# A change to a kernel

A Trainium2 kernel in raw Bass. Each change is traced through the code before it is run; then its result is given, and at the end why.

## The inputs

From the reference program:

~~~python
D_MODEL = 1024
BATCH = 1
SEQ = 1024
DEPTH = 1
DEC_BATCH = 8
DEC_SEQ = 8
PAST_LEN = 2048
PAGE_SIZE = 128
HEAD_DIM = 64
N_ATT_HEADS = 12
ATT_WIDTH = N_ATT_HEADS * HEAD_DIM
CONV_WIDTH = D_MODEL - ATT_WIDTH
MIX_WIDTH = ATT_WIDTH + CONV_WIDTH
CONV_K = 31
DILATED_BRANCHES = ((128, 1), (512, 4), (2048, 16))
MAX_WINDOW = 2048
N_BUCKETS = 32
MAX_EXACT = N_BUCKETS // 2
MAX_DISTANCE = 2048
N_MEM = 256
X_HEADS = 4
X_HEAD_DIM = D_MODEL // X_HEADS
D_FF = -(-(8 * D_MODEL) // (3 * 256)) * 256
EPS = 1e-6
ATT_SCALE = HEAD_DIM ** -0.5
X_SCALE = X_HEAD_DIM ** -0.5
kernel_name = 'hybrid_dilated_conformer_decoder_step'
_drawn_inputs = setup_inputs
def setup_inputs(seed: int = 0) -> dict:
    key = jax.random.key(seed)
    ks = jax.random.split(key, 32)
    f32 = jnp.float32
    buf_len = min(MAX_WINDOW, PAST_LEN)
    def nrm(k, shape, scale=1.0):
        return jax.random.normal(k, shape, f32) * scale
    def gain(k, shape):
        return 1.0 + 0.05 * jax.random.normal(k, shape, f32)
    return {
        'x_prompt': nrm(ks[0], (BATCH, SEQ, D_MODEL)),
        'x_sample': nrm(ks[1], (DEC_BATCH, DEC_SEQ, D_MODEL)),
        'mem_prompt': nrm(ks[2], (BATCH, N_MEM, D_MODEL)),
        'cache_win_k': nrm(ks[3], (DEPTH, DEC_BATCH, buf_len, N_ATT_HEADS, HEAD_DIM)),
        'cache_win_v': nrm(ks[4], (DEPTH, DEC_BATCH, buf_len, N_ATT_HEADS, HEAD_DIM)),
        'cache_conv': nrm(ks[5], (DEPTH, DEC_BATCH, CONV_K - 1, CONV_WIDTH), 0.5),
        'cache_mem_k': nrm(ks[6], (DEPTH, DEC_BATCH, N_MEM, X_HEADS, X_HEAD_DIM)),
        'cache_mem_v': nrm(ks[7], (DEPTH, DEC_BATCH, N_MEM, X_HEADS, X_HEAD_DIM)),
        'rpb_table': nrm(ks[8], (N_BUCKETS, N_ATT_HEADS), 0.5),
        'norm_mix_g': gain(ks[9], (DEPTH, D_MODEL)),
        'w_in': nrm(ks[10], (DEPTH, D_MODEL, 3 * ATT_WIDTH + 2 * CONV_WIDTH), D_MODEL ** -0.5),
        'conv_w': nrm(ks[11], (DEPTH, CONV_K, CONV_WIDTH), CONV_K ** -0.5),
        'conv_b': nrm(ks[12], (DEPTH, CONV_WIDTH), 0.02),
        'conv_ln_g': gain(ks[13], (DEPTH, CONV_WIDTH)),
        'conv_ln_b': nrm(ks[14], (DEPTH, CONV_WIDTH), 0.02),
        'w_out': nrm(ks[15], (DEPTH, MIX_WIDTH, D_MODEL), MIX_WIDTH ** -0.5),
        'norm_x_g': gain(ks[16], (DEPTH, D_MODEL)),
        'norm_mem_g': gain(ks[17], (DEPTH, D_MODEL)),
        'w_xq': nrm(ks[18], (DEPTH, D_MODEL, X_HEADS * X_HEAD_DIM), D_MODEL ** -0.5),
        'w_xk': nrm(ks[19], (DEPTH, D_MODEL, X_HEADS * X_HEAD_DIM), D_MODEL ** -0.5),
        'w_xv': nrm(ks[20], (DEPTH, D_MODEL, X_HEADS * X_HEAD_DIM), D_MODEL ** -0.5),
        'w_xo': nrm(ks[21], (DEPTH, X_HEADS * X_HEAD_DIM, D_MODEL), (X_HEADS * X_HEAD_DIM) ** -0.5),
        'norm_ffn_g': gain(ks[22], (DEPTH, D_MODEL)),
        'w_ffn_gate': nrm(ks[23], (DEPTH, D_MODEL, D_FF), D_MODEL ** -0.5),
        'w_ffn_up': nrm(ks[24], (DEPTH, D_MODEL, D_FF), D_MODEL ** -0.5),
        'w_ffn_down': nrm(ks[25], (DEPTH, D_FF, D_MODEL), D_FF ** -0.5),
        'norm_final_g': gain(ks[26], (D_MODEL,)),
    }
def setup_inputs(seed=0):
    import zlib
    import numpy as np
    out = dict(_drawn_inputs(seed))
    spreads = {}
    factors = {'conv_b': 4.631, 'conv_ln_g': 2.787, 'conv_ln_b': 8.0, 'norm_x_g': 8.0}
    for name, (base, spread) in spreads.items():
        noise = np.random.default_rng([zlib.crc32(name.encode()), seed]).standard_normal(out[name].shape)
        drawn = base * np.exp(spread * noise) if base else spread * noise
        out[name] = __import__('jax').numpy.asarray(drawn.astype(out[name].dtype))
    for name, factor in factors.items():
        out[name] = (out[name] * factor).astype(out[name].dtype)
    return out
~~~

## The kernel

This version passes the check below. Parts that the changes do not touch are left out, as marked.

~~~python
import math
from contextlib import ExitStack
import numpy as np
import concourse.bass as bass
from concourse import mybir
F32 = mybir.dt.float32
F32R = mybir.dt.float32r
ALU = mybir.AluOpType
ACT = mybir.ActivationFunctionType
AX = mybir.AxisListType
P = 128
D = 1024
KC = D // P
TP = 1024
NB, NI = 8, 8
TS = NB * NI
T = TP + TS
# ... lines 18 to 22 left out
AW = HD * NH
CW = D - AW
PAIRS = NH // 2
TAPS, HIST = 31, 30
BUF = 2048
# ... lines 28 to 37 left out
FAR, NEAR = 6, 4
KT = FAR + NEAR
# ... lines 40 to 50 left out
def layer_step(nc, A):
    ctx = ExitStack()
    with ctx:
# ... lines 54 to 72 left out
        vs_nat = sb("vs_nat", [P, AW], where=s_new)
# ... lines 74 to 79 left out
        x_work = sb("x_work", [P, 4, D], where=s0)
        g_mix = sb("g_mix", [P, D], where=s0)
# ... lines 82 to 90 left out
        squares_of_x = work[:, 0:D]
        x_all = xT[:, :, :].rearrange("p k t -> p (k t)")
        x_nat = [x_all[:, t * D:(t + 1) * D] for t in range(QT)] + [work[:, 2 * T:2 * T + D]]
# ... lines 94 to 116 left out
        p_T = sb("p_T", [P, 20 * P], where=s2)
        kt01 = sb("kt01", [P, 4, 512], where=s2)
        kt2 = sb("kt2", [P, 4, 256], where=s2)
        vn = sb("vn", [P, 2, KT, 2 * P], where=s2)
        srow = sb("srow", [P, KT * P + TS], where=s2)
        d_row = sb("d_row", [P, KT * P], where=s2)
        d_new = sb("d_new", [P, 4, TS], where=s2)
        pT_s = sb("pT_s", [P, KT + 1, P], where=s2)
        o_sb = sb("o_sb", [P, P], where=s2)
        smax = sb("smax", [P, 2, 4], where=s2)
        nmax = sb("nmax", [P, 2, 2], where=s2)
        rsum = sb("rsum", [P, 2, 2], where=s2)
        rinv_p = sb("rinv_p", [P, 2, 2], where=s2)
        rrec = sb("rrec", [P, 2, P], where=s2)
        smx = sb("smx", [P, 8], where=s2)
        snm = sb("snm", [P, 1], where=s2)
        srs = sb("srs", [P, 1], where=s2)
        srr = sb("srr", [P, 1], where=s2)
        gap = sb("gap", [P, GAP], where=s2)
        strip = [sb(f"strip{i}", [P, STRIP], where=s2) for i in range(2)]
        d_strip = sb("d_strip", [P, BUF + NI], where=s2)
# ... lines 138 to 151 stand in the diff
        s3m = ExitStack()
        mk_T = sb("mk_T", [P, KC, NM], where=s3m)
        mv_nat = sb("mv_nat", [P, 2, D], where=s3m)
        def norm_tools(where, tag):
            return dict(sq=[sb(f"sq{i}{tag}", [P, T], where=where) for i in range(2)],
                        acc=sb(f"acc{tag}", [P, T], where=where),
                        diag=sb(f"diag{tag}", [P, 9, P], where=where),
                        rms=sb(f"nrms{tag}", [P, 9], where=where),
                        rinv=sb(f"nrinv{tag}", [P, 9], where=where))
        s3a = ExitStack()
        m_hi = sb("m_hi", [P, KC, NM], F32R, s3a)
        m_lo = sb("m_lo", [P, KC, NM], F32R, s3a)
        m_v = [sb(f"m_v{i}", [P, NM], where=s3a) for i in range(2)]
        mk_nat = sb("mk_nat", [P, 2, D], where=s3a)
        factor_x = sb("factor_x", [P, T], where=s3a)
        s3b = ExitStack()
        qx_s = sb("qx_s", [P, KC, TS], where=s3b)
        qx = sb("qx", [P, KC, TP], where=s3b)
        s3b.close()
        s3n = ExitStack()
        tools_x = norm_tools(s3n, "x")
        m_stat = sb("m_stat", [P, 6], where=s3n)
# ... lines 174 to 179 stand in the diff
        xmx = sb("xmx", [P, 2], where=s3c)
        xm = sb("xm", [P, 2], where=s3c)
        xrs = sb("xrs", [P, 2], where=s3c)
        xrr = sb("xrr", [P, 2], where=s3c)
        ckt = [sb(f"ckt{i}", [P, 512], where=s3c) for i in range(2)]
        cq_pad = [sb(f"cq_pad{i}", [P, 320], where=s3c) for i in range(2)]
        cs = [sb(f"cs{i}", [P, NM], where=s3c) for i in range(2)]
        cp_T = [sb(f"cp_T{i}", [P, 2, P], where=s3c) for i in range(2)]
        c_out = [sb(f"c_out{i}", [P, D], where=s3c) for i in range(2)]
        c_stat = sb("c_stat", [P, 2, 4], where=s3c)
        s3c.close()
        c_kv = [qx[:, 2 * i:2 * i + 2, :] for i in range(4)]
        s3m.close()
        s4 = ExitStack()
        tools_f = norm_tools(s4, "f")
        act_hi = sb("act_hi", [P, 2, T], F32R, s4)
        act_lo = sb("act_lo", [P, 2, T], F32R, s4)
        gated = sb("gated", [P, 2, T], where=s4)
        f_th = sb("f_th", [P, T], where=s4)
        f_in = sb("f_in", [P, T], where=s4)
# ... lines 200 to 203 left out
        y_nat = [sb(f"y_nat{i}", [P, D], where=s5) for i in range(QT + 1)]
        s5.close()
        N_OUT = FIRST_QKV + 3 * PAIRS
        M_TILES = [("O", 0), ("O", 1), ("O", 2), ("M", 0), ("O", 3), ("M", 1), ("O", 4), ("M", 2), ("O", 5), ("M", 3),
                   ("O", 6), ("M", 4), ("O", 7), ("M", 5), ("M", 6), ("Q", 0), ("M", 7), ("Q", 1), ("M", 8), ("M", 9),
# ... lines 209 to 263 left out
        vn_in = sem("vn_in")
# ... lines 265 to 270 left out
        t_full = [sem(f"t_full{i}") for i in range(3)]
        t_free = [sem(f"t_free{i}") for i in range(3)]
        st_ready = sem("st_ready")
        sr_done = sem("sr_done")
# ... lines 275 to 296 left out
        m_step = sem("m_step")
# ... lines 298 to 375 left out
        STEPS, UNITS = 4 * PAIRS, 2 * PAIRS
# ... lines 377 to 383 left out
            return slice(0, (a + 1) * P) if s == 0 else slice((a + 1) * P, 9 * P)
        FILL = {}
        def number(kind, at, count):
            for i in range(count):
                FILL[kind, at, i] = len(FILL)
        for d in range(STEPS):
            u, second = divmod(d, 2)
            if d:
                number("P", d - 1, 5)
            if second:
                number("K2", u, 2)
                if u:
                    number("OS", u - 1, 1)
                number("O", d - 1, 1)
                if u:
                    number("OT", u - 1, 1)
            else:
                number("K0", u, 4)
                if u:
                    number("PS", u - 1, 3)
                number("K1", u, 4)
# ... lines 405 to 412 stand in the diff
        KEY_DMAS = (6, 6, 2)
        VALUE_DMAS = 10
        def member(u, g):
            return 2 * (u // 4) + g // 2, 2 * (u % 4) + g % 2
        def member_columns(g):
            return slice(P * (g // 2), P * (g // 2) + P)
        NEW_TILES = ((0, 4), (4, 8), (8, 11))
        block = ctx.enter_context(nc.Block())
        @block.sync
        def _(sp_):
            def hold(s, value):
                sp_.wait_ge(s, value)
                sp_.sem_inc(tick, 1)
            def load_w(n, src):
                slot, use = weight_turn(n)
                if n >= 2:
                    sp_.wait_ge(w_ready[slot], use - 1)
                sp_.dma_start(w_raw[slot][:, :].rearrange("p (k c) -> p k c", c=P), src)\
                   .then_inc(w_loaded[slot], 16)
            def w_cols(w, c0):
# ... lines 433 to 478 left out
            cv_rows = A["cache_win_v"].rearrange("b t c -> (b t) c")
            kept = [(cache, A[name].rearrange("b t c -> (b t) c"))
                    for cache, name in ((ck_rows, "out_sk"), (cv_rows, "out_sv"))]
# ... lines 482 to 509 left out
            def load_sample_strip(p):
                for g in range(4):
                    for hh in range(2):
                        row, head = 32 * g + NI * hh, 2 * member(4 * p, g)[0] + hh
                        sp_.dma_start(d_strip[row:row + NI, :],
                                      bass.AP(tensor=A["g_scratch"].tensor, offset=head * GL + ZERO - 7,
                                              ap=[[1, NI], [1, BUF + NI]])).then_inc(d_loaded, 16)
            def load_far(rows, into, u, f0, f1, arrived):
                p, e = divmod(u, 4)
                cols = slice(2 * p * P, (2 * p + 2) * P)
                for b in range(2):
                    row0 = (2 * e + b) * BUF
                    groups = rows[row0:row0 + NEAR0, cols].rearrange("(g r) c -> g r c", r=16)
                    sp_.dma_start(into[0:96, b, 0:f1 - f0, :], groups[:, f0:f1, :]).then_inc(arrived, 16)
                groups = rows[2 * e * BUF:(2 * e + 2) * BUF, cols].rearrange("(b g r) c -> g b r c", b=2, r=16)
                for f in range(f0, f1):
                    g0 = 32 * (f // 2)
                    sp_.dma_start(into[96:P, :, f - f0, :], groups[g0:g0 + 32, :, 6 + f % 2, :]).then_inc(arrived, 16)
            def near_tiles(src, u, b, t0, t1):
                p, e = divmod(u, 4)
                row0 = (2 * e + b) * BUF + NEAR0
                return src[row0 + t0 * P:row0 + t1 * P, 2 * p * P:(2 * p + 2) * P]\
                    .rearrange("(t p) c -> p t c", p=P)
            def load_keys(u, j):
                buf, arrived = kb[(3 * u + j) % 2], kn_in[(3 * u + j) % 2]
                if j < 2:
                    load_far(ck_rows, buf, u, 4 * j, 4 + 2 * j, arrived)
                if j:
                    for b in range(2):
# ... lines 539 to 545 stand in the diff
                f = FILL[f"K{j}", u, 1 if j == 2 else 3]
                sp_.wait_ge(t_full[f % 3], f // 3 + 1)
            def load_x_again(t):
                rows, src = (P, x_p[t * P:(t + 1) * P, :]) if t < QT else (TS, x_s)
                sp_.dma_start(x_again[t][0:rows, :], src).then_inc(x_loaded[t // 3], 16)
            def load_m(i):
                kind, j = M_TILES[i]
                slot, use = m_place(kind, j)
                if slot < 2 or use > 1:
                    sp_.wait_ge(w_ready[slot], use - 1)
                name, c = {"O": ("w_out", j), "Q": ("w_xq", j), "M": (("w_xk", "w_xv")[j % 2], j // 2)}[kind]
                sp_.dma_start(w_raw[slot][:, :].rearrange("p (k c) -> p k c", c=P), w_cols(A[name], c * P))\
                   .then_inc(w_loaded[slot], 16)
            store_v(4)
            sp_.wait_ge(ln_step, 22)
            load_strips(0)
            sp_.wait_ge(d_made, 1)
            load_sample_strip(0)
            store_k(5)
            sp_.wait_ge(k_out, 96)
            load_keys(0, 0)
# ... lines 567 to 572 left out
            for b in range(NB):
                sp_.dma_start(A["out_sk"][b, BUF - NI:BUF, :], ks_nat[b * NI:(b + 1) * NI, :]).then_inc(stored, 16)
                sp_.dma_start(A["out_sv"][b, BUF - NI:BUF, :], vs_nat[b * NI:(b + 1) * NI, :]).then_inc(stored, 16)
            for u in range(UNITS):
                keys_turned(u, 0)
                load_keys(u, 2)
                if u < UNITS - 1:
                    keys_turned(u, 1)
                    load_keys(u + 1, 0)
                    if u % 4 == 3:
                        sp_.wait_ge(d_made, u // 4 + 2)
                        sp_.wait_ge(dn_made, u // 4 + 1)
                        load_sample_strip(u // 4 + 1)
                    keys_turned(u, 2)
                    load_keys(u + 1, 1)
                    if u % 2:
                        sp_.wait_ge(sc_free, 12 * (u + 1))
                        load_strips(u // 2 + 1)
                if u:
                    f = FILL["OS", u - 1, 0]
                    sp_.wait_ge(t_full[f % 3], f // 3 + 1)
                    load_values(u)
# ... lines 595 to 604 stand in the diff
            keys_turned(UNITS - 1, 2)
            load_x_again(4)
            load_x_again(5)
            sp_.wait_ge(sc_free, 6 * STEPS)
            load_x_again(6)
            load_x_again(7)
# ... lines 611 to 619 stand in the diff
            def load_w_at(n, i, per, src):
                slot, use = weight_turn(n, i, per)
                hold(w_ready[slot], use - 1)
                sp_.dma_start(w_raw[slot][:, :].rearrange("p (k c) -> p k c", c=P), src)\
                   .then_inc(w_loaded[slot], 16)
            sp_.wait_ge(m_kv_done, 2 * KC)
            sp_.dma_start(A["out_mk"].rearrange("(t p) c -> p t c", p=P), mk_nat[:, :, :]).then_inc(mk_out, 16)
            sp_.dma_start(A["out_mv"].rearrange("(t p) c -> p t c", p=P), mv_nat[:, :, :]).then_inc(stored, 16)
            for c in range(2):
                load_w(N_XO + c, w_cols(A["w_xo"], c * P))
            for n in range(2 * NB):
                name, b = (("cache_mem_k", n) if n < NB else ("cache_mem_v", n - NB))
                if n < 4:
                    sp_.wait_ge(xs_ready, QT * (n + 1))
                elif n < NB + 4:
                    sp_.wait_ge(ct_turned[1], 2 * (n - 3))
                else:
                    sp_.wait_ge(co_ready, 2 * (n - NB - 3))
                sp_.dma_start(c_kv[n % 4][:, :, :], A[name][b, :, :].rearrange("(t p) c -> p t c", p=P))\
                   .then_inc(c_in[n % 4], 16)
            with sp_.Fori(1, KC // 2) as i:
# ... lines 641 to 683 left out
        def _(pool):
# ... lines 685 to 708 left out
            def bias_rows(p):
                pool.wait_ge(d_loaded, 128 * (p + 1))
                if p:
                    pool.wait_ge(sr_done, 12 * p)
                far = d_row[:, 0:FAR * P].rearrange("p (f n) -> p f n", n=P)
                groups = d_strip[:, BUF + NI - 1:BUF + NI - 1 - NEAR0:-1].rearrange("p (g r) -> p r g", r=16)
                pool.tensor_copy(far[:, :, 0:96], groups[:, 0:FAR, :])
                for q in range(3):
                    pool.tensor_copy(far[:, 2 * q:2 * q + 2, 96:P], groups[:, 6:8, 32 * q:32 * q + 32])
                pool.tensor_copy(d_row[:, FAR * P:KT * P], d_strip[:, 7 + NEAR * P:7:-1]).then_inc(d_made, 1)
            def spread_sums(d):
                if d:
                    f = FILL["P", d - 1, 4]
                    pool.wait_ge(t_full[f % 3], f // 3 + 1)
# ... lines 723 to 728 left out
            for d in range(STEPS):
# ... lines 730 to 732 left out
            def split_m(i):
# ... lines 734 to 737 left out
                else:
                    f = FILL["OS", UNITS - 1, 0]
                    pool.wait_ge(t_full[f % 3], f // 3 + 1)
# ... lines 741 to 751 left out
        def _(pe):
# ... lines 753 to 860 left out
            def fill(kind, at, i=0):
                f = FILL[kind, at, i]
                if f >= 3:
                    pe.wait_ge(t_free[f % 3], f // 3)
                return bank[4 + f % 3], t_full[f % 3]
            def emptied(kind, at, count):
                for i in range(max(0, count - 3), count):
                    f = FILL[kind, at, i]
                    pe.wait_ge(t_free[f % 3], f // 3 + 1)
            def turn_keys(u, j):
# ... lines 871 to 873 left out
                for i in range(2 if j == 2 else 4):
                    out, full = fill(f"K{j}", u, i)
                    for k in range(4):
                        g, t = (i, k) if j < 2 else (2 * i + k // 2, k % 2)
                        last = pe.transpose(out[:, k * P:(k + 1) * P], kb[q % 2][:, g % 2, t, member_columns(g)],
                                            ident[:, :])
                    last.then_inc(full, 1)
            def sample_scores(u, j):
                emptied(f"K{j}", u, 2 if j == 2 else 4)
                if 3 * u + j:
                    pe.wait_ge(sr_done, 3 * u + j)
                else:
                    pe.wait_ge(kv_done, 36)
                for g in range(4):
                    c, b = member(u, g)
                    keys = kt2[:, g, :] if j == 2 else kt01[:, g, :]
                    last = pe.matmul(bank[7][32 * g:32 * g + 32, 0:256 if j == 2 else 512], q_blk[:, c, b, :], keys,
# ... lines 891 to 897 left out
                last.then_inc(st_ready, 1)
# ... lines 899 to 920 left out
                    last.then_inc(full, 1)
            def values(d):
                c, a = divmod(d, 4)
                emptied("P", d, 5)
                out, full = fill("O", d)
                for s, qb in enumerate((a, 7 - a)):
                    for k in range(qb + 1):
                        for h in range(2):
                            at = 9 * h + (a + 1) * s + k
                            last = pe.matmul(out[HD * h:HD * h + HD, s * P:(s + 1) * P],
                                             v_nat[c][:, k, HD * h:HD * h + HD], p_T[:, at * P:(at + 1) * P],
                                             start=k == 0, stop=k == qb)
                last.then_inc(full, 1)
            def turn_sample_p(u):
                pe.wait_ge(sx_done, u + 1)
                for i, (t0, t1) in enumerate(NEW_TILES):
                    out, full = fill("PS", u, i)
                    for t in range(t0, t1):
                        n = P if t < KT else TS
                        last = pe.transpose(out[0:n, (t - t0) * P:(t - t0 + 1) * P], srow[:, t * P:t * P + n], ident[:, :])
# ... lines 941 to 952 stand in the diff
            def turn_sample_out(u):
                emptied("OS", u, 1)
                out, full = fill("OT", u)
                pe.transpose(out[:, 0:P], o_sb[:, :], ident[:, :]).then_inc(full, 1)
            pe.wait_ge(qkv_done, 9 * PAIRS)
            pe.wait_ge(kv_done, 6 * PAIRS)
            for d in range(STEPS):
                u, second = divmod(d, 2)
                if d:
                    turn_p(d - 1)
                turn_keys(u, 2 if second else 0)
                if u and not second:
                    turn_sample_p(u - 1)
                scores(d)
                if second:
                    sample_scores(u, 1)
                    if u:
                        sample_values(u - 1)
                    sample_scores(u, 2)
                else:
                    sample_scores(u, 0)
                    turn_keys(u, 1)
                if d:
                    values(d - 1)
# ... lines 977 to 984 stand in the diff
                if t % 3 == 0:
                    pe.wait_ge(x_loaded[t // 3], 48)
                for j in range(2):
                    if t:
                        pe.wait_ge(xr_done[j], t)
                    for k in range(4):
                        last = pe.transpose(bank[6 + j][:, k * P:k * P + rows],
                                            x_again[t][0:rows, (4 * j + k) * P:(4 * j + k + 1) * P],
                                            ident[0:rows, 0:rows])
                    last.then_inc(xr_turned, 1)
            def turn_memory(t):
                pe.wait_ge(m_step, 6 + t)
                for j in range(2):
                    if t:
                        pe.wait_ge(m_lo_done, j + 1)
                    else:
                        pe.wait_ge(xr_done[j], QT + 1)
                    for k in range(4):
                        last = pe.transpose(bank[6 + j][:, k * P:(k + 1) * P],
                                            mn[t][:, (4 * j + k) * P:(4 * j + k + 1) * P], ident[:, :])
# ... lines 1005 to 1072 left out
            def project_out(j):
# ... lines 1074 to 1080 left out
                def beside_it(g, third):
                    if (j, g, third) == (0, 0, 2):
                        turn_sample_out(UNITS - 1)
                        for b in range(3):
                            pe.wait_ge(t_free[b], FILLS[b])
                        pe.wait_ge(sr_done, 3 * UNITS)
# ... lines 1087 to 1090 left out
                    if (g, third) == (0, 1):
                        for m in turned_beside(("O", j)):
                            turn_mem(m)
                project("O", j, r_ready, free, beside_it)
            def project_q(j):
# ... lines 1096 to 1102 left out
                def beside_it(g, third):
                    if third == 1 and g < len(turned_beside(("Q", j))):
                        turn_mem(turned_beside(("Q", j))[g])
                    if (j, g, third) == (0, 1, 2):
                        pe.wait_ge(m_kv_done, 6)
                        norm_sums(tools_x, 0)
                project("Q", j, xq_ready, free, beside_it)
                if j == 0:
                    norm_factors(tools_x, 0, bank[3:6])
            pe.wait_ge(sc_free, 6 * STEPS)
            for kind, j in M_TILES:
                if kind == "O":
# ... lines 1115 to 1269 left out
        def _(act):
            act.wait_ge(pool_step, 5)
            act.activation(first_root[:, :], eps[:, :], ACT.Sqrt)
            for t in range(QT + 1):
                rows, at = (P if t < QT else TS), slice(t, t + 1)
                act.wait_ge(x_in[t], 16)
                act.activation(squares_of_x[0:rows, :], x_nat[t][0:rows, :], ACT.Square,
                               accum_out=ssq[0:rows, at]).then_inc(x_rms, 1)
                act.wait_ge(x_rms, 2 * t + 1)
                act.activation(rms[0:rows, at], ssq[0:rows, at], ACT.Sqrt, bias=eps[0:rows, 0:1],
                               scale=1.0 / D).then_inc(x_rms, 1)
# ... lines 1281 to 1303 left out
            def read_kv(c, which, j):
# ... lines 1305 to 1311 left out
                dst, new = (v_nat[c], vs_nat) if which else (k_nat, ks_nat)
# ... lines 1313 to 1325 left out
            for n in QKV:
                if n == SUM_TILE + 1:
                    for c in range(2):
                        act.wait_ge(ln_step, 6 + c)
                        act.activation(ln_sq[:, c, :], y_conv[:, c, :], ACT.Square).then_inc(ln_act, 1)
# ... lines 1331 to 1340 left out
            def filled(kind, at, i=0):
                f = FILL[kind, at, i]
                act.wait_ge(t_full[f % 3], f // 3 + 1)
                return bank[4 + f % 3], t_free[f % 3]
            def turned_p(d):
                for i in range(5):
                    src, free = filled("P", d, i)
                    if i == 4 and d:
                        f = FILL["O", d - 1, 0]
                        act.wait_ge(t_free[f % 3], f // 3 + 1)
                    act.activation(p_T[:, 4 * i * P:4 * i * P + 512], src[:, :], ACT.Copy).then_inc(free, 1)
            def softmax(d):
                for e in range(4):
                    h, s = e % 2, e // 2
                    act.wait_ge(nm_ready, 4 * d + e + 1)
                    act.activation(sp[:, h, segment(d, s)], sp[:, h, segment(d, s)], ACT.Exp, bias=nmax[:, h, s:s + 1],
                                   accum_out=rsum[:, h, s:s + 1]).then_inc(ex_done, 1)
            def sample_softmax(u):
                act.wait_ge(snm_done, 2 * u + 2)
                act.activation(srow[:, :], srow[:, :], ACT.Exp, bias=snm[:, 0:1], accum_out=srs[:, 0:1])\
                   .then_inc(sx_done, 1)
            def turned_sample_p(u):
                for i, (t0, t1) in enumerate(NEW_TILES):
                    src, free = filled("PS", u, i)
                    full = min(t1, KT)
                    last = act.activation(pT_s[:, t0:full, :], src[:, 0:(full - t0) * P]
                                          .rearrange("p (t n) -> p t n", n=P), ACT.Copy)
                    if t1 > KT:
                        last = act.activation(pT_s[0:TS, KT, :], src[0:TS, (KT - t0) * P:(KT - t0 + 1) * P], ACT.Copy)
                    last.then_inc(free, 1)
            for d in range(STEPS):
# ... lines 1372 to 1378 left out
            turned_p(STEPS - 1)
            sample_softmax(UNITS - 1)
            turned_sample_p(UNITS - 1)
            def attended_hi(g):
                t0, n = GROUPS[g]
                for k in range(KC):
                    act.activation(g_hi[:, k, t0:t0 + n], xT[:, k, t0:t0 + n], ACT.Copy).then_inc(cv_hi, 1)
            act.wait_ge(ln_step, 22)
            act.wait_ge(v_out, 96)
            f = FILL["O", STEPS - 1, 0]
            act.wait_ge(t_free[f % 3], f // 3 + 1)
            attended_hi(0)
            attended_hi(1)
            f = FILL["OT", UNITS - 1, 0]
            act.wait_ge(t_free[f % 3], f // 3 + 1)
            attended_hi(2)
            for t in range(QT + 1):
                n = P if t < QT else TS
                if t in (0, 2, 5):
                    act.wait_ge(cv_lo, KC * (1 + (0, 2, 5).index(t)))
                act.wait_ge(xr_turned, 2 * t + 1)
                act.activation(xT[:, 0:4, t * P:t * P + n],
                               bank[6][:, :].rearrange("p (k n) -> p k n", k=4)[:, :, 0:n],
                               ACT.Copy).then_inc(xr_done[0], 1)
            act.wait_ge(m_in, 48)
# ... lines 1404 to 1410 stand in the diff
            def square(tools, turn, i, s):
                act.wait_ge(r_added, 6 * i + (30 * turn + 6 + 3 * s + 3))
                act.sem_inc(tick, 1)
                act.activation(tools["sq"][s][:, :], xT[:, 2 * i + s, :], ACT.Square).then_inc(r_squared, 1)
            def squares(tools, turn):
                with act.Fori(0, KC // 2) as i:
                    for s in range(2):
                        square(tools, turn, i, s)
            def root(tools, turn):
                act.wait_ge(n_sum, turn + 1)
# ... lines 1421 to 1426 stand in the diff
                    act.activation(m_hi[:, 4 * j:4 * j + 4, t * P:(t + 1) * P],
                                   bank[6 + j][:, :].rearrange("p (k n) -> p k n", k=4), ACT.Copy).then_inc(m_hi_done, 1)
            def read_memory(j):
                slot, use = m_place("M", j)
                act.wait_ge(w_used[slot], use)
                src = bank[6 + j % 2][:, 0:NM]
                act.activation(m_v[j // 2 % 2][:, :] if j % 2 else mk_T[:, j // 2, :], src, ACT.Copy)\
                   .then_inc(m_read, 1)
            for kind, j in M_TILES[:M_TILES.index(("O", KC - 1))]:
                if (kind, j) == ("O", 2):
                    memory_hi(0)
                    memory_hi(1)
                if kind == "O":
                    square(tools_x, 0, j // 2, j % 2)
                else:
                    read_memory(j)
            for g, (t0, n) in enumerate(GROUPS):
                act.wait_ge(r_added, 3 * KC + 3 + g + 1)
                for k in range(KC):
                    act.activation(g_hi[:, k, t0:t0 + n], xT[:, k, t0:t0 + n], ACT.Copy,
                                   scale=gains[:, k:k + 1]).then_inc(n_hi, 1)
            square(tools_x, 0, KC // 2 - 1, 1)
            for kind, j in M_TILES[M_TILES.index(("O", KC - 1)):]:
                if kind == "M":
                    read_memory(j)
                elif (kind, j) == ("Q", 0):
                    root(tools_x, 0)
            for v in range(XH * QT + 4):
                if v < XH * QT:
# ... lines 1456 to 1459 left out
                    act.activation(xp[v % 2][:, :], bank[v % 2][:, 0:NM], ACT.Exp, bias=xmx[:, v % 2:v % 2 + 1],
                                   accum_out=xrs[:, v % 2:v % 2 + 1]).then_inc(xe_done, 1)
# ... lines 1462 to 1482 left out
            def exp_of(e):
                act.wait_ge(c_dve, 2 * e + 2)
                act.activation(cs[e][:, :], bank[4 + e][:, 0:NM], ACT.Exp, bias=c_stat[:, e, 1:2],
                               accum_out=c_stat[:, e, 2:3]).then_inc(c_act, 1)
# ... lines 1487 to 1541 left out
            for k in range(KC):
# ... lines 1543 to 1545 left out
                act.activation(tools_f["sq"][k % 2][:, :], xT[:, k, :], ACT.Square).then_inc(r_squared, 1)
# ... lines 1547 to 1559 left out
        def _(dve):
# ... lines 1561 to 1699 left out
            dve.memset(vs_nat[:, :], 0.0).then_inc(dve_step, 1)
            for n in QKV:
                for g in range(3):
# ... lines 1703 to 1725 left out
                    elif n == SQ_TILE + 1:
                        dve.wait_ge(ln_step, 22)
                        dve.memset(d_strip[:, :], 0.0).then_inc(d_made, 1)
            dve.memset(d_new[:, :, :], MASKED)
            dve.memset(pT_s[TS:P, KT, :], 0.0).then_inc(dve_step, 1)
            def filled(kind, at, i=0):
                f = FILL[kind, at, i]
                dve.wait_ge(t_full[f % 3], f // 3 + 1)
                return bank[4 + f % 3], t_free[f % 3]
            def new_rows(p):
                dve.wait_ge(d_loaded, 128 * (p + 1))
                if p:
                    dve.wait_ge(sr_done, 12 * p)
                else:
                    dve.wait_ge(dve_step, 9)
                for e in range(4):
                    for g in range(4):
                        rows = slice(32 * g, 32 * g + 32)
                        at = NI * member(e, g)[1]
                        last = dve.tensor_copy(d_new[rows, e, at:at + NI], d_strip[rows, 7::-1])
                last.then_inc(dn_made, 1)
            def turned_keys(u, j):
                for i in range(2 if j == 2 else 4):
                    src, free = filled(f"K{j}", u, i)
                    dst = kt2[:, 2 * i:2 * i + 2, :].rearrange("p b n -> p (b n)") if j == 2 else kt01[:, i, :]
                    dve.tensor_copy(dst, src[:, :]).then_inc(free, 1)
            def bias_scores(d):
                if d % 4 == 0:
                    dve.wait_ge(strip_loaded, 32 * (d // 4 + 1))
                for m, (h, s, at, n, key0, qb, of) in enumerate(chunks(d)):
                    dve.wait_ge(sc_ready, 6 * d + m + 1)
                    first = P * (qb + 1) - key0
                    dve.tensor_tensor_reduce(out=sp[:, h, at:at + n], in0=bank[of][:, 0:n],
                                             in1=strip[h][:, first:first - n:-1], scale=1.0, scalar=LOWEST,
                                             op0=ALU.add, op1=ALU.max, accum_out=smax[:, h, s:s + 1]).then_inc(sc_free, 1)
# ... lines 1761 to 1773 left out
            def bias_sample(u, j):
                e = u % 4
                n = 256 if j == 2 else 512
                dve.wait_ge(st_ready, 3 * u + j + 1)
# ... lines 1778 to 1781 left out
                last = dve.tensor_tensor_reduce(out=srow[:, 512 * j:512 * j + n], in0=bank[7][:, 0:n],
                                                in1=d_row[:, 512 * j:512 * j + n], scale=1.0, scalar=LOWEST,
                                                op0=ALU.add, op1=ALU.max, accum_out=smx[:, j:j + 1])
                if j == 2:
                    last = dve.tensor_tensor_reduce(out=srow[:, KT * P:], in0=bank[7][:, 256:256 + TS],
                                                    in1=d_new[:, e, :], scale=1.0, scalar=LOWEST,
                                                    op0=ALU.add, op1=ALU.max, accum_out=smx[:, 3:4])
                last.then_inc(sr_done, 1)
                if j == 2:
                    dve.wait_ge(sr_done, 3 * u + 3)
# ... lines 1792 to 1797 left out
            def read_values(d):
                c, a = divmod(d, 4)
                src, free = filled("O", d)
                for s, qb in enumerate((a, 7 - a)):
                    last = dve.tensor_tensor(xT[:, c, qb * P:(qb + 1) * P], src[:, s * P:(s + 1) * P],
                                             p_T[:, (18 + s) * P:(19 + s) * P], ALU.mult)
                last.then_inc(free, 1)
            def scale_sample(u):
                src, free = filled("OS", u)
# ... lines 1807 to 1815 left out
                                           src[half, 0:P].rearrange("p (c b r) -> p c b r", c=2, b=2)
                                           [:, :, :, NI * hh:NI * hh + NI])
                last.then_inc(free, 1)
            for d in range(STEPS):
                u, second = divmod(d, 2)
                if d % 8 == 0:
                    new_rows(d // 8)
                turned_keys(u, 2 if second else 0)
                if u and not second:
                    inverse_sample_sum(u - 1)
                bias_scores(d)
                bias_sample(u, 1 if second else 0)
                if second:
                    if u:
                        scale_sample(u - 1)
                    bias_sample(u, 2)
                else:
                    turned_keys(u, 1)
                inverse_sums(d, 0)
                inverse_sums(d, 1)
                if d:
# ... lines 1837 to 1844 stand in the diff
                    dve.wait_ge(cv_hi, KC * g + k + 1)
                    dve.tensor_tensor(g_lo[:, k, t0:t0 + n], xT[:, k, t0:t0 + n], g_hi[:, k, t0:t0 + n].bitcast(F32),
                                      ALU.subtract).then_inc(cv_lo, 1)
            dve.wait_ge(v_out, 96)
            attended_lo(0, range(KC))
            attended_lo(1, range(KC // 2))
            scale_sample(UNITS - 1)
            attended_lo(1, range(KC // 2, KC))
            read_sample(UNITS - 1)
            attended_lo(2, range(KC))
            for t in range(QT + 1):
                n = P if t < QT else TS
                if t in (0, 2, 5):
                    dve.wait_ge(cv_lo, KC * (1 + (0, 2, 5).index(t)))
                dve.wait_ge(xr_turned, 2 * t + 2)
                dve.tensor_copy(xT[:, 4:8, t * P:t * P + n],
                                bank[7][:, :].rearrange("p (k n) -> p k n", k=4)[:, :, 0:n])\
                   .then_inc(xr_done[1], 1)
            def add_group(n0, turn, i, s, g):
                t0, n = GROUPS[g]
                slot, use = weight_turn(n0 + s, i, 2)
# ... lines 1866 to 1869 left out
                place = xT[:, 2 * i + s, t0:t0 + n]
                dve.tensor_tensor(place, bank[3 * s + g][:, 0:n], place, ALU.add).then_inc(r_added, 1)
            def add_square(tools, turn, i, s):
                dve.wait_ge(r_squared, 2 * i + (KC * turn + s + 1))
                dve.wait_ge(r_summed, 2 * i + ((KC + 1) * turn + s + 1))
                dve.tensor_tensor(tools["acc"][:, :], tools["acc"][:, :], tools["sq"][s][:, :], ALU.add)\
# ... lines 1876 to 1894 left out
            def read_mem(j):
                dve.wait_ge(m_kv_turned, j + 1)
                dve.tensor_copy((mv_nat if j % 2 else mk_nat)[:, :, (j // 2) * P:(j // 2 + 1) * P],
                                bank[6 + j % 2][:, 0:NM].rearrange("p (t c) -> p t c", t=2))\
                   .then_inc(m_kv_done, 1)
            def add_out_group(j, g):
# ... lines 1901 to 1903 left out
                else:
                    slot, use = m_place("O", j)
                    dve.wait_ge(w_used[slot], use)
                place = xT[:, j, t0:t0 + n]
# ... lines 1908 to 1910 left out
                dve.tensor_tensor(place, residual_banks[j % 2][g][:, 0:n], place, ALU.add).then_inc(r_added, 1)
            def read_q(j):
                slot, use = m_place("Q", j)
                for g, (t0, n) in enumerate(GROUPS):
                    if g < 2:
                        dve.wait_ge(xq_ready, 2 * j + g + 1)
                    else:
                        dve.wait_ge(w_used[slot], use)
                        dve.scalar_tensor_tensor(out=qx_s[:, j, :], in0=residual_banks[j % 2][g][:, LAST_P:n],
                                                 scalar=XD ** -0.5, in1=factor_x[:, TP:T], op0=ALU.mult, op1=ALU.mult)
                    t1 = min(t0 + n, TP)
                    dve.scalar_tensor_tensor(out=qx[:, j, t0:t1], in0=residual_banks[j % 2][g][:, 0:t1 - t0],
                                             scalar=XD ** -0.5, in1=factor_x[:, t0:t1], op0=ALU.mult, op1=ALU.mult)\
                       .then_inc(xq_done, 1)
            residual_banks = [bank[0:3], bank[3:6]]
            dve.memset(tools_x["acc"][:, :], 0.0).then_inc(r_summed, 1)
            dve.sem_inc(r_added, 6)
            for j in range(KC - 1):
                for m in turned_beside(("O", j)):
# ... lines 1930 to 1932 left out
                if j == 0:
                    dve.wait_ge(m_in, 48)
                    dve.wait_ge(m_step, 4)
                    dve.reciprocal(m_rinv, m_rms).then_inc(m_step, 1)
                    dve.wait_ge(m_step, 5)
                    for t in range(2):
                        dve.scalar_tensor_tensor(out=mn[t], in0=mn[t], scalar=m_rinv[:, t:t + 1], in1=g_mem,
                                                 op0=ALU.mult, op1=ALU.mult).then_inc(m_step, 1)
                add_square(tools_x, 0, j // 2, j % 2)
# ... lines 1942 to 1948 left out
            for m in turned_beside(("O", KC - 1)):
# ... lines 1950 to 1957 left out
            add_square(tools_x, 0, KC // 2 - 1, 1)
            for m in turned_beside(("Q", 0)):
                read_mem(m)
            inverse_roots(tools_x, 0)
            diagonals(tools_x, 0)
            dve.wait_ge(n_bc, 3)
            for g, (t0, n) in enumerate(TOKEN_BANKS):
                dve.tensor_copy(factor_x[:, t0:t0 + n], bank[3 + g][:, 0:n]).then_inc(x_factor, 1)
# ... lines 1966 to 2021 left out
            for e in range(2):
# ... lines 2023 to 2026 left out
                dve.tensor_scalar(c_out[e][:, 512:D], bank[7][:, :], c_stat[:, e, 3:4], None, ALU.mult)\
# ... lines 2028 to 2094 left out
            def sum_squares(k):
                dve.wait_ge(r_squared, 2 * KC + k + 1)
                dve.wait_ge(r_summed, 2 * (KC + 1) + k + 1)
                dve.tensor_tensor(tools_f["acc"][:, :], tools_f["acc"][:, :], tools_f["sq"][k % 2][:, :], ALU.add)\
                   .then_inc(r_summed, 1)
            def add_down(n, i=None):
                for r in range(24):
# ... lines 2102 to 2113 left out
                    place = xT[:, o, t0:t0 + w]
                    dve.tensor_tensor(place, bank[6 + r % 2][:, 0:w], place, ALU.add).then_inc(d_added, 1)
# ... lines 2116 to 2126 left out
            for t in range(QT + 1):
                n = P if t < QT else TS
                dve.wait_ge(y_turned, 2 * t + 2)
                dve.tensor_scalar(y_nat[t][0:n, 512:D], (bank[1], bank[6])[t % 2][0:n, :],
# ... lines 2131 to 2136 left out
_OUTS = [('out_yp', (1, TP, D)), ('out_ys', (NB, NI, D)), ('out_pk', (1, 1, TP, NH, HD)),
# ... lines 2138 to 2178 left out
~~~

## The check

Each version is built for the chip and then run in the instruction-level simulator with its race detector on. The run must end, and the outputs must be finite and agree with the reference within bounds. A version can fail by a data race, a semaphore race, a deadlock, NaN or inf, wrong values, a read of memory that it has not written, or a refusal by the build. The simulator fills memory that was never written with NaN and refuses most reads of bytes that still belong to an earlier tile. The race detector takes semaphore waits and drains, with what follows from them, as order. Queue order serves between TensorE's matmuls and transposes, except in the row-tile case below; on another engine it does not order a compute instruction's write after an earlier compute instruction's read, whatever the distance. It also counts as data races, when nothing orders them, two engines on one PSUM bank and 32-partition quadrant, reads included; two matmuls from different row tiles of one tiling mode into one bank and quadrant; and two Pool instructions in which different Q7 cores both read or both write the same 16 partitions, the cores being counted from each operand's start partition. A wait on an engine's compute instruction covers its earlier compute instructions. Most reads of SBUF or PSUM bytes last written under another tensor's name are refused, padding included.

## Change 1, to the kernel above

~~~diff
--- before.py
+++ after.py
@@ -138,14 +138,14 @@
         kb = [sb(f"kb{i}", [P, 2, 4, 2 * P], where=s2) for i in range(2)]
         s2.close()
         s_kv.close()
-        halves = [d_strip[:, i * D:(i + 1) * D] for i in range(2)]
+        kt_flat = kt01[:, :, :].rearrange("p g n -> p (g n)")
+        halves = [kt_flat[:, 0:D], kt_flat[:, D:2 * D]]
         for i in range(2):
             flat = kb[i][:, :, :, :].rearrange("p b t c -> p (b t c)")
             halves += [flat[:, 0:D], flat[:, D:2 * D]]
         x_again = halves + [strip[i][:, 0:D] for i in range(2)] + [kt2[:, :, :].rearrange("p g n -> p (g n)")]
-        kt_flat = kt01[:, :, :].rearrange("p g n -> p (g n)")
-        mn = [kt_flat[:, 0:D], kt_flat[:, D:2 * D]]
-        g_mem = d_row[:, 0:D]
+        EARLY = 4
+        vn_early = d_strip[:, 0:2 * EARLY * 2 * P].rearrange("p (b t c) -> p b t c", b=2, t=EARLY)
         s3 = ExitStack()
         g_hi = sb("g_hi", [P, KC, T], F32R, s3)
         g_lo = sb("g_lo", [P, KC, T], F32R, s3)
@@ -174,6 +174,8 @@
         m_ssq, m_rms, m_rinv = m_stat[:, 0:2], m_stat[:, 2:4], m_stat[:, 4:6]
         s3n.close()
         s3a.close()
+        mn = [mk_nat[:, t, :] for t in range(2)]
+        g_mem = factor_x[:, 0:D]
         s3c = ExitStack()
         xp = [sb(f"xp{i}", [P, NM], where=s3c) for i in range(2)]
         xp_T = [sb(f"xp_T{i}", [P, 2, 512], where=s3c) for i in range(2)]
@@ -405,8 +407,8 @@
                 if d:
                     number("O", d - 1, 1)
         number("P", STEPS - 1, 5)
+        number("O", STEPS - 1, 1)
         number("PS", UNITS - 1, 3)
-        number("O", STEPS - 1, 1)
         number("OS", UNITS - 1, 1)
         number("OT", UNITS - 1, 1)
         FILLS = [len(range(b, len(FILL), 3)) for b in range(3)]
@@ -539,7 +541,10 @@
                         at, t0 = (2, 0) if j == 1 else (0, 2)
                         sp_.dma_start(buf[:, b, at:at + 2, :], near_tiles(ck_rows, u, b, t0, t0 + 2)).then_inc(arrived, 16)
             def load_values(u):
-                load_far(cv_rows, vn, u, 0, FAR, vn_in)
+                if u == UNITS - 1:
+                    load_far(cv_rows, vn[:, :, EARLY:FAR, :], u, EARLY, FAR, vn_in)
+                else:
+                    load_far(cv_rows, vn, u, 0, FAR, vn_in)
                 for b in range(2):
                     sp_.dma_start(vn[:, b, FAR:KT, :], near_tiles(cv_rows, u, b, 0, NEAR)).then_inc(vn_in, 16)
             def keys_turned(u, j):
@@ -595,10 +600,12 @@
                 if u == UNITS - 2:
                     sp_.wait_ge(d_made, 4)
                     sp_.wait_ge(dn_made, 3)
-                    load_x_again(0)
-                    load_x_again(1)
+                    load_far(cv_rows, vn_early, UNITS - 1, 0, EARLY, vn_in)
                     load_m(3)
                     load_m(4)
+            sp_.wait_ge(st_ready, 3 * UNITS - 1)
+            load_x_again(0)
+            load_x_again(1)
             keys_turned(UNITS - 1, 1)
             load_x_again(2)
             load_x_again(3)
@@ -611,9 +618,10 @@
             sp_.wait_ge(st_ready, 3 * UNITS)
             load_x_again(8)
             load_m(2)
+            f = FILL["OS", UNITS - 1, 0]
+            sp_.wait_ge(t_full[f % 3], f // 3 + 1)
             for t in range(2):
                 sp_.dma_start(mn[t], A["mem_prompt"][t * P:(t + 1) * P, :]).then_inc(m_in, 16)
-            sp_.wait_ge(sr_done, 3 * UNITS)
             sp_.dma_start(g_mem, A["norm_mem_g"].partition_broadcast(P)).then_inc(m_in, 16)
             for i in range(5, len(M_TILES)):
                 load_m(i)
@@ -941,12 +949,14 @@
                     last.then_inc(full, 1)
             def sample_values(u):
                 emptied("PS", u, 3)
-                pe.wait_ge(vn_in, 16 * VALUE_DMAS * (u + 1))
+                last_unit = u == UNITS - 1
+                pe.wait_ge(vn_in, 16 * (VALUE_DMAS * (u + 1) + (2 if last_unit else 0)))
                 out, full = fill("OS", u)
                 for t in range(KT + 1):
                     for g in range(4):
                         c = member(u, g)[0]
-                        keys = vn[:, g % 2, t, member_columns(g)] if t < KT else vs_nat[:, c * P:(c + 1) * P]
+                        place = vn_early if last_unit and t < EARLY else vn
+                        keys = place[:, g % 2, t, member_columns(g)] if t < KT else vs_nat[:, c * P:(c + 1) * P]
                         last = pe.matmul(out[32 * g:32 * g + 32, 0:P], pT_s[:, t, 32 * g:32 * g + 32], keys,
                                          start=t == 0, stop=t == KT)
                 last.then_inc(full, 1)
@@ -977,8 +987,8 @@
                 if second and u:
                     turn_sample_out(u - 1)
             turn_p(STEPS - 1)
+            values(STEPS - 1)
             turn_sample_p(UNITS - 1)
-            values(STEPS - 1)
             sample_values(UNITS - 1)
             def turn_x_again(t):
                 rows = P if t < QT else TS
@@ -1404,7 +1414,7 @@
             for t in range(2):
                 if t:
                     act.wait_ge(m_step, 2 * t)
-                act.activation(factor_x[:, 0:D], mn[t], ACT.Square, accum_out=m_ssq[:, t:t + 1]).then_inc(m_step, 1)
+                act.activation(tools_x["sq"][0][:, 0:D], mn[t], ACT.Square, accum_out=m_ssq[:, t:t + 1]).then_inc(m_step, 1)
                 act.wait_ge(m_step, 2 * t + 1)
                 act.activation(m_rms[:, t:t + 1], m_ssq[:, t:t + 1], ACT.Sqrt, bias=eps[:, 0:1], scale=1.0 / D)\
                    .then_inc(m_step, 1)
@@ -1421,6 +1431,7 @@
                 for a, z, n in ((0, QT, P), (QT, QT + 1, TS)):
                     act.activation(tools["rms"][0:n, a:z], bank[7][0:n, a:z], ACT.Sqrt, bias=eps[0:n, 0:1],
                                    scale=1.0 / D).then_inc(n_rms, 1)
+            act.wait_ge(m_step, 4)
             def memory_hi(t):
                 for j in range(2):
                     act.wait_ge(m_turned, 2 * t + j + 1)
@@ -1837,8 +1848,8 @@
                     read_values(d - 1)
                 if second and u:
                     read_sample(u - 1)
+            read_values(STEPS - 1)
             inverse_sample_sum(UNITS - 1)
-            read_values(STEPS - 1)
             def attended_lo(g, chunks):
                 t0, n = GROUPS[g]
                 for k in chunks:
~~~

### Trace

1. Hunks, in order.
 - `halves` moves from `d_strip` to `kt01`. `vn_early` becomes a view of `d_strip` (2·4·256 = 2048 of its 2056 columns).
 - `mn` moves from `kt01` to `mk_nat`, and `g_mem` from `d_row` to `factor_x`.
 - FILL gives the last "O" a number before the last "PS".
 - `load_values` loads only far tiles 4 and 5 for the last unit, plus the near tiles.
 - At `u == UNITS - 2`, SP issues the far tiles 0 to 3 of unit 11 into `vn_early`, on `vn_in`. `load_x_again(0)` and `(1)` move behind a wait on `st_ready`.
 - `mn` loads wait on the last "OS". The `sr_done` wait before `g_mem` goes.
 - PE's `sample_values` has a new threshold and a new source. `values(STEPS - 1)` moves ahead of `turn_sample_p`.
 - ACT squares memory into `tools_x["sq"][0]` and adds a wait on `m_step` 4. DVE moves `read_values(STEPS - 1)` earlier.

2. Constants: `STEPS, UNITS = 4 * PAIRS, 2 * PAIRS`. `member` uses `u // 4` as a pair of columns, and `c = divmod(d, 4)[0]` indexes six pairs, so PAIRS is 6, UNITS 12 and STEPS 24. This agrees with `d_made` reaching 4 (the memset and three `bias_rows`) and `dn_made` reaching 3.

3. Last FILL order. It becomes P 23 (five), O 23, PS 11 (three), OS 11, OT 11. PE does `turn_p(23)`, `values(23)`, `turn_sample_p(11)`, `sample_values(11)`, then `turn_sample_out` later. ACT empties P and then PS. DVE empties O 23, then OS. The producer order and the numbering match. `values(23)` waits for the P fills to be emptied by ACT, which reads them in `turned_p(STEPS - 1)`; besides those fills, that waits only for O 22. `turn_sample_p` waits for `sx_done`, which rests on `snm_done` from `bias_sample(11, 2)`, already ahead of `read_values(23)` in DVE order. No cycle appears there.

4. Is `d_strip` free and completely filled for `vn_early`? SP waits `d_made` 4 and `dn_made` 3. The first follows Pool's `bias_rows(2)`, the second DVE's `new_rows(2)`, the last readers of `d_strip`. `load_far` writes `into[0:96, b, 0:4, :]` for b = 0, 1 and `into[96:P, :, f, :]` for f = 0..3, so all 128 partitions and all four tiles are written, under the name `d_strip`. The old and new writes are ordered through those readers. In `load_values(11)`, `vn[:, :, EARLY:FAR, :]` is given as `into`, and indices 0:2 land in tiles 4 and 5. The destinations are complete.

5. Count of `vn_in`. A normal unit has 2 + 6 far DMAs and 2 near, 10 in all, or 160. Unit 11 has an early group of 2 + 4 = 6, a late far group of 2 + 2 = 4, and 2 near: 12, or 192. The final threshold 16·(120 + 2) = 1952 equals the total 1600 + 160 + 192. The last wait therefore needs everything, and it counts correctly.

6. Can the earlier threshold, for unit 10, be met by the wrong DMAs? PE's `sample_values(10)` is called at d = 23, with `pe.wait_ge(vn_in, 16 * (VALUE_DMAS * (u + 1) + ...))` = 1760. SP at u = 10 does: wait for OS 9 full; `load_values(10)`, adding 160 from 1600; then wait `d_made` 4 and `dn_made` 3; then the early `load_far`, adding up to 96 on the same `vn_in`.
 Before the change, `load_values(u)` was issued only behind `t_full` of OS u−1, which PE raises after its own wait on the previous group. Thus two groups were never in flight together.

7. Does anything between the two groups show that the first has landed? `d_made` 4 comes from `bias_rows(2)`, whose printed waits are `d_loaded` 384 and `sr_done` 24. `dn_made` 3 comes from `new_rows(2)`, at d = 16, before unit 8's scores. Both belong to the strip loaded for units 8 to 11, and neither waits on `vn_in` for unit 10. By u = 10 they are normally already met. SP issue order is not enough: the Trainium skill's DMA page says that completion is not FIFO per issuing engine, and that two in-flight DMAs sharing one semaphore can let an intermediate threshold pass early.
 With numbers: 1600, plus 64 from four landed unit 10 DMAs, plus 96 from the six early ones, is 1760. By this count alone, PE would then pass while six DMAs of unit 10 into `vn` are unfinished. The wait can be met by different increments, as far as its own count shows. It is also the only printed wait that guards `vn` for unit 10.

8. Could PE's other waits before that point order it? `emptied("PS", 10, 3)` and `st_ready` and `sr_done` steps concern scores and probabilities, not `vn`. SP does not wait for `vn_in` in the printed lines. `load_m(3)` and `load_m(4)` come after. On the printed lines the suspicion stands, and its consequence would also be an unordered read of `vn` against the DMA writes.

9. `kt01` as x tiles: SP waits `st_ready` 35 = after `sample_scores(11, 1)`, the last reader of `kt01`; that step needs no later SP work. The increments come from PE in order. `load_x_again(2)` to `(5)` keep their `keys_turned` waits, and the rest keep theirs on `sc_free` and `st_ready`. The group waits on `x_loaded[...]` at 48 need all three loads of each group, so moving 0 and 1 does not mix counts.

10. Reused memory for `mn`, `g_mem` and the squares: the `mn` load now waits for OS 11, which follows PE's last reads of `vn`, `pT_s` and `vn_early`. The exact addresses of `mk_nat`, `factor_x` and `sq` against the old s2 tiles cannot be formed, since sizes before `p_T` are left out. `mn` is read by ACT after `m_in` 48, and DVE's scaling waits `m_step` 4. `factor_x` as `g_mem` is overwritten later by DVE itself, after the `n_bc` wait, which follows the memory products by way of `m_kv_done`. The new ACT wait on `m_step` 4 is met by its own four increments, so it does not hang.

11. Weighing. Unit 11's early DMAs are issued while unit 10's may still be in flight, and PE's wait at 1760 does not by itself separate them. The data race on `vn` would follow from an early pass of that wait, so the semaphore finding ranks first. The unseen placement of `mk_nat` is a lesser, undecided risk. The forecast is a semaphore race on `vn_in` at `sample_values(10)`.

Verdict before the run: it fails with a semaphore race (chance of passing: 7 in 100).

### Result

The version passed the check. It also gave the right result on a Trainium2 chip.

## Why change 1 passed

A near version read memory that it had not written, or went out of bounds:

~~~text
RuntimeError: Attempt to read data for sbuf tensor d_strip (id: 82) accessed memory that's potentially conflicting with
  - m_stat (line 57, 
~~~

From that version to this one:

~~~diff
--- before.py
+++ after.py
@@ -145,8 +145,6 @@
             halves += [flat[:, 0:D], flat[:, D:2 * D]]
         x_again = halves + [strip[i][:, 0:D] for i in range(2)] + [kt2[:, :, :].rearrange("p g n -> p (g n)")]
-        mn = [d_strip[:, i * D:(i + 1) * D] for i in range(2)]
         EARLY = 4
         vn_early = d_strip[:, 0:2 * EARLY * 2 * P].rearrange("p (b t c) -> p b t c", b=2, t=EARLY)
-        g_mem = d_row[:, 0:D]
         s3 = ExitStack()
         g_hi = sb("g_hi", [P, KC, T], F32R, s3)
@@ -177,4 +175,6 @@
         s3n.close()
         s3a.close()
+        mn = [mk_nat[:, t, :] for t in range(2)]
+        g_mem = factor_x[:, 0:D]
         s3c = ExitStack()
         xp = [sb(f"xp{i}", [P, NM], where=s3c) for i in range(2)]
@@ -623,5 +623,4 @@
             for t in range(2):
                 sp_.dma_start(mn[t], A["mem_prompt"][t * P:(t + 1) * P, :]).then_inc(m_in, 16)
-            sp_.wait_ge(sr_done, 3 * UNITS)
             sp_.dma_start(g_mem, A["norm_mem_g"].partition_broadcast(P)).then_inc(m_in, 16)
             for i in range(5, len(M_TILES)):
@@ -1416,5 +1415,5 @@
                 if t:
                     act.wait_ge(m_step, 2 * t)
-                act.activation(factor_x[:, 0:D], mn[t], ACT.Square, accum_out=m_ssq[:, t:t + 1]).then_inc(m_step, 1)
+                act.activation(tools_x["sq"][0][:, 0:D], mn[t], ACT.Square, accum_out=m_ssq[:, t:t + 1]).then_inc(m_step, 1)
                 act.wait_ge(m_step, 2 * t + 1)
                 act.activation(m_rms[:, t:t + 1], m_ssq[:, t:t + 1], ACT.Sqrt, bias=eps[:, 0:1], scale=1.0 / D)\
@@ -1433,4 +1432,5 @@
                     act.activation(tools["rms"][0:n, a:z], bank[7][0:n, a:z], ACT.Sqrt, bias=eps[0:n, 0:1],
                                    scale=1.0 / D).then_inc(n_rms, 1)
+            act.wait_ge(m_step, 4)
             def memory_hi(t):
                 for j in range(2):
~~~

The place most easily broken is the new home of `mn`. In the near version it was a view of `d_strip`. `m_stat` is written by the first square's `accum_out=m_ssq[:, t:t + 1]`, before `mn[1]` is read, so bytes shared with the view then change owner; the read refused is likely ACT's of `mn[1]` or DVE's later one. `vn_early` is unlikely: its reads finish before OS 11 is full, which SP awaits before loading `mn`. The part of the message shown names these two tensors, not the instruction.

`mn = [mk_nat[:, t, :] for t in range(2)]` prevents this: `s3n` opens while `s3a` is open, so `mk_nat` and `m_stat` are live together and cannot overlap. With `g_mem` in `factor_x`, the squares must leave it, hence `tools_x["sq"][0]`. Apart from its in-place scaling of `mn`, DVE overwrites `mk_nat` only after `m_kv_turned`, which PE raises in lines left out, presumably after its transposes of `mn`.

On `vn_in`, the printed lines show no order between unit 10's DMAs and the early six; the checker nevertheless accepts them. The Trainium skill's DMA page says completion is not FIFO, so without such a wait an early pass on a chip would stay possible; one correct chip run would not exclude it.

The trace in hindsight. Steps 6 to 8 decided the forecast: "The wait can be met by different increments". The sums 1600, 1760 and 1952 recount, and the DMA page's rule was quoted rightly. What was assumed without checking is that no other wait of PE covers the two groups; the `kn_in` wait in `turn_keys(11, 2)`, ahead of `sample_values(10)`, does, and step 8 left it out. The data race on `vn` in steps 8 and 11 rested on the same assumption and was not reported either. The passing version does not have that exposure: by the page too, the full count of the later keys shows that the earlier writes of those engines have landed. Nothing printed states the checker's treatment of DMAs from one queue.

Step 10 said that the exact addresses against the old s2 tiles "cannot be formed", which is true, and left the placement as a risk. It did not ask about the new tiles among themselves: the nesting of `s3a` and `s3n` already shows `mk_nat`, `factor_x` and `m_stat` as separate live tiles.

To carry over. When a reused buffer is read under an old tensor's name, check which later tiles are written over its bytes before the last such read; a view in a tile still open beside them is safe from that. Two DMA groups in flight on one semaphore are a chip risk by the DMA page where a partial count is all that guards the first; here the full count of later DMAs on the same queue and all 16 engines, waited for before, covers them.
